# A change to a kernel

A Trainium2 kernel in raw Bass for eight cores. Each change is traced through the code before it is run; then its result is given, and at the end why.

## The inputs

From the reference program:

~~~python
D_MODEL = 1024
BATCH = 4
SEQ = 8192
DEPTH = 1
D_MIX = D_MODEL
D_POOL = D_MIX // 2
D_CONV = D_MIX - D_POOL
POOL_WINDOWS = (2, 4, 8, 16)
N_POOL_GROUPS = len(POOL_WINDOWS)
POOL_GROUP_W = D_POOL // N_POOL_GROUPS
CONV_WIDTH = 31
LN_EPS = 1e-5
DEEPNORM_ALPHA = (2.0 * DEPTH) ** 0.25
DEEPNORM_BETA = (8.0 * DEPTH) ** -0.25
IN_SPLITS = (D_POOL, D_POOL, 2 * D_CONV, D_CONV)
D_IN = sum(IN_SPLITS)
def setup_inputs(seed: int = 0) -> dict:
    key = jax.random.key(seed)
    ks = jax.random.split(key, 20)
    f32 = jnp.float32
    nrm = lambda k, shape, s: (jax.random.normal(k, shape, f32) * s)
    inputs = {
        "x": nrm(ks[0], (BATCH, SEQ, D_MODEL), 1.0),
        "c": nrm(ks[1], (BATCH, D_MODEL), 1.0),
        "w_ada": nrm(ks[2], (D_MODEL, 3 * D_MODEL), 0.5 * D_MODEL ** -0.5),
        "b_ada": nrm(ks[3], (3 * D_MODEL,), 0.01),
        "w_in": nrm(ks[4], (D_MODEL, D_IN), D_MODEL ** -0.5),
        "b_in": nrm(ks[5], (D_IN,), 0.01),
        "w_pool": nrm(ks[6], (N_POOL_GROUPS, POOL_GROUP_W, POOL_GROUP_W), DEEPNORM_BETA * POOL_GROUP_W ** -0.5),
        "b_pool": nrm(ks[7], (N_POOL_GROUPS, POOL_GROUP_W), 0.01),
        "ls_pool": 1.0 + nrm(ks[8], (D_POOL,), 0.02),
        "w_dw": nrm(ks[9], (CONV_WIDTH, 1, D_CONV), CONV_WIDTH ** -0.5),
        "b_dw": nrm(ks[10], (D_CONV,), 0.01),
        "ln_conv_g": 1.0 + nrm(ks[11], (D_CONV,), 0.02),
        "ln_conv_b": nrm(ks[12], (D_CONV,), 0.01),
        "w_pw": nrm(ks[13], (D_CONV, D_CONV), DEEPNORM_BETA * D_CONV ** -0.5),
        "b_pw": nrm(ks[14], (D_CONV,), 0.01),
        "w_out": nrm(ks[15], (D_MIX, D_MODEL), DEEPNORM_BETA * D_MIX ** -0.5),
        "b_out": nrm(ks[16], (D_MODEL,), 0.01),
        "ln_post_g": 1.0 + nrm(ks[17], (D_MODEL,), 0.02),
        "ln_post_b": nrm(ks[18], (D_MODEL,), 0.01),
    }
    return inputs
~~~

## The kernel

This version passes the check below. Parts that the changes do not touch are left out, as marked.

~~~python
import numpy as np
from contextlib import ExitStack
import concourse.bass as bass
import concourse.mybir as mybir
from concourse.bass_utils import run_bass_kernel_spmd
F32 = mybir.dt.float32
BF16 = mybir.dt.bfloat16
AF = mybir.ActivationFunctionType
ALU = mybir.AluOpType
AX = mybir.AxisListType
D = 1024
DIN = 2560
SEQ = 8192
NCORES = 8
TOK = 4096
TT = 512
NSUB = TT // 128
NT = TOK // TT
HL = 32
HU = 16
W = HU + TT
KW = 31
NPH = 8
NV = TT // NPH
# ... lines 25 to 31 left out
C_C, C_BIN, C_BPOOL, C_LS, C_LNG, C_LNB, C_BPW, C_MASK, C_INVC, C_BADA, C_BDW = (
    0, 8, 28, 32, 36, 40, 44, 48, 49, 113, 129)
NCOL = 129 + 32
SEMS = (
    "d_cols", "d_brow", "d_bout", "d_xin0", "d_xin1", "d_xin2", "d_xf0", "d_xf1",
    "d_l0", "d_l1", "d_l2", "d_l3", "d_stl0", "d_stl1", "d_stl2", "d_stl3",
    "d_f0", "d_f1", "d_f2", "d_f3", "d_st0", "d_st1", "d_st2", "d_st3",
    "d_wtab", "d_wa0", "d_wa1", "d_wa2", "d_wa3", "d_wa4", "d_wa5", "d_wa6", "d_wa7", "d_wg",
    "d_win0", "d_win1", "d_win2", "d_win3", "d_win4", "d_wpool", "d_wpw", "d_gpb", "d_wout",
# ... lines 41 to 49 stand in the diff
def pf_groups():
    order = [("mod", 0, 0)]
    for k in range(NT):
        b = k - 1
        order += [("sig", k, j) for j in range(4)]
        if k == 0:
            order += [("sigh", 0, j) for j in range(4)]
        order += [("a", k, j) for j in range(4)]
# ... lines 58 to 75 stand in the diff
            order += [("op", k, i) for i in range(8)]
    return order
def freed_by(key):
    kind, k, i = key
    if kind in ("u", "za", "sig", "zb"):
        return kind, 4 * k + i + 1
    if kind in ("uh", "sigh", "gate"):
        return kind, i + 1
    if kind == "ah":
# ... lines 85 to 98 left out
def build_nc():
    nc = bass.Bass("TRN2", target_bir_lowering=False)
    def din(name, shape):
        return nc.dram_tensor(name, shape, F32, kind="ExternalInput").ap()
    x = din("x", [HL + TOK, D])
    cols = din("cols", [128, NCOL])
    rows = din("rows", [2, 1024])
    wtab = din("wtab", [128, 32 * ND * NPH])
    gpb = din("gpb", [128, 2 * D])
    w_ada = din("w_ada", [D, 3 * D])
    w_in = din("w_in", [D, DIN])
    w_pool = din("w_pool", [4, 128, 128])
    w_pw = din("w_pw", [512, 512])
    w_out = din("w_out", [D, D])
    y = nc.dram_tensor("y", [TOK, D], F32, kind="ExternalOutput").ap()
    with ExitStack() as es:
# ... lines 115 to 118 left out
        S = {n: es.enter_context(nc.semaphore(n)) for n in SEMS}
        colt = sb("colt", [128, NCOL], F32)
        bprow = sb("bprow", [1, D], BF16)
        gpbt = sb("gpbt", [128, 2 * D], F32)
# ... lines 123 to 125 left out
        epst = sb("epst", [128, 1], F32)
# ... lines 127 to 133 left out
        wout = sb("wout", [128, 8, D], BF16)
        wpw = sb("wpw", [128, 4, 512], BF16)
        wpool = sb("wpool", [128, 4, 128], BF16)
# ... lines 137 to 142 left out
        xn = sb("xn", [128, NSUB, D], BF16)
# ... lines 144 to 150 left out
        rstd = sb("rstd", [128, NV], F32)
# ... lines 152 to 162 left out
        yb, ya, szb, sza, pooled, lnv, sig = [av(i) for i in range(7)]
# ... lines 164 to 170 left out
        csq = arena[:, 6, :].rearrange("p (g t) -> p g t", t=NV)
# ... lines 172 to 183 left out
        def col(c, n=1):
            return colt[:, c:c + n]
# ... lines 186 to 193 left out
        wg = fball[:].rearrange("p a b -> p (a b)").bitcast(BF16).rearrange("p (c n) -> p c n", n=D)
        gate = gpbt[:, 0:D]
        boutst = gpbt[0:1, D:2 * D]
# ... lines 197 to 204 left out
        def fslot(n):
            i = n - 4 * (NT - 1)
            if i < 0:
                r = n % NF
                return (fbuf[r], fst[r], fmv[r], fve[r], frs[r], fnm[r], "d_f%d" % r, 16 * (n // NF + 1),
                        "d_st%d" % r, n - NF if n >= NF else None)
            if i < 3:
                return xin[i][:], lst[i], lmv[i], lve[i], lrs[i], lnm[i], "d_l%d" % i, 16, "d_stl%d" % i, None
            return (ubuf[:].rearrange("p a b -> p (a b)")[:, 0:D], fst[3], fmv[3], fve[3], frs[3], fnm[3],
                    "d_l3", 16, "d_stl3", n - NF)
        def sp(e):
            def load_x(n):
                xt, _, _, _, _, _, sem, _, last = xslot(n)
                if last is not None:
                    e.wait_ge(S["xn"], last + 1)
# ... lines 220 to 224 left out
            def load_f(n):
                ft, _, _, _, _, _, sem, _, st, _ = fslot(n)
                i = n - 4 * (NT - 1)
                if i == 3:
                    e.wait_ge(S["pooled"], 4 * NT)
                elif i >= 0:
                    e.wait_ge(S["xn"], 4 * NT + 1)
                elif n >= NF:
                    e.wait_ge(S[st], 16 * (n // NF))
                else:
                    e.wait_ge(S["gmod"], 2)
                r0 = HL + n * 128
                e.dma_start(out=ft, in_=x[r0:r0 + 128, :]).then_inc(S[sem], 16)
            def store(n):
                ft, _, _, _, _, _, _, _, st, _ = fslot(n)
# ... lines 240 to 248 stand in the diff
                    e.wait_ge(S["vh"], 4)
                else:
                    e.wait_ge(S["halov"], k)
                    e.wait_ge(S["cv"], 4 * k)
                for q in range(NPH):
                    e.dma_start(out=v8[NC16 * q:NC16 * (q + 1)].rearrange("p g j t -> p g (j t)"),
                                in_=vsrc[:, q].rearrange("p j t -> p (j t)")).then_inc(S["d_v8"], 16)
            def to_channels(k):
                e.wait_ge(S["cnorm"], k + 1)
                for q in range(NPH):
                    e.dma_start(out=cnb[:, q].rearrange("p j t -> p (j t)"),
                                in_=cbf[NC16 * q:NC16 * (q + 1)].rearrange("p (g j) t -> p g (j t)", j=4)
                                ).then_inc(S["d_cn"], 16)
# ... lines 262 to 272 stand in the diff
                to_phases(k)
                if k + 1 < NT:
                    load_x(nx + 3)
                if b >= 1:
# ... lines 277 to 280 left out
                        load_f(4 * b + s)
                if k + 2 < NT:
                    for s in range(3):
                        load_x(nx + 4 + s)
# ... lines 285 to 290 stand in the diff
                if b >= 0:
                    store(4 * b)
                    store(4 * b + 1)
# ... lines 294 to 305 stand in the diff
                if n >= NB:
                    sem, count = freed_by(groups[n - NB])
                    e.wait_ge(S[sem], count)
                return pF[n % NB]
            def transposes(k, q):
                if q == 0:
                    e.wait_ge(S["xn"], 5 + 4 * k)
                    if k == 0:
                        e.wait_ge(S["hth"], 8)
                    if k == 1:
                        e.wait_ge(S["htr"], 8)
                if q >= 2:
                    if k == 0:
                        e.wait_ge(S["htr"], 2 * (q - 1))
                    else:
                        e.wait_ge(S["ht"], 8 * (k - 1) + 2 * (q - 1))
                for c in (2 * q, 2 * q + 1):
                    for s in range(NSUB):
                        ins = e.transpose(
                            out=pT[q % 2][:, (c % 2) * 512 + s * 128:(c % 2) * 512 + (s + 1) * 128],
                            in_=xn[:, s, c * 128:(c + 1) * 128], identity=ident[:])
                ins.then_inc(S["tr"], 1)
            def in_proj(kind, k, i, m):
                if k == 0:
                    e.wait_ge(S["htm"], 8)
                    e.wait_ge(S["d_win%d" % (m // 4)], 16)
                else:
                    e.wait_ge(S["ht"], 8 * k)
                bk = take(kind, k, i)
                for kc in range(8):
                    ins = e.matmul(bk[:], lhsT=win[:, kc, m * 128:(m + 1) * 128], rhs=hT[:, kc, :],
                                   start=(kc == 0), stop=(kc == 7))
                ins.then_inc(S["ip"], 1)
            def in_proj_halo(kind, i, m):
# ... lines 340 to 342 left out
                for kc in range(8):
                    ins = e.matmul(bk[:, 0:HL], lhsT=win[:, kc, m * 128:(m + 1) * 128], rhs=hTh[:, kc, :],
                                   start=(kc == 0), stop=(kc == 7))
                ins.then_inc(S["iph"], 1)
            def conv(k, i):
                if i == 0:
                    e.wait_ge(S["d_v8"], 128 * (k + 1))
                if k == 0:
                    e.wait_ge(S["wconv"], 2 * i + 2)
                bk = take("cv", k, i)
                for g in range(8):
                    gr = 8 * i + g
                    for d in range(ND):
                        ins = e.matmul(bk[:, g * NV:(g + 1) * NV], lhsT=wconv[:, gr, d, :],
                                       rhs=v8[:, gr // 4, gr % 4, NH - d:NH - d + NV],
                                       start=(d == 0), stop=(d == ND - 1))
                ins.then_inc(S["cv"], 1)
            def stats(k):
                e.wait_ge(S["cvo"], 4 * k + 4)
                bk = take("st", k, 0)
                for gr in range(32):
                    e.matmul(bk[:, 0:NV], lhsT=blk[:], rhs=cbf[:, gr, :], start=(gr == 0), stop=(gr == 31))
                e.wait_ge(S["csq"], 4 * k + 4)
                for gr in range(32):
                    ins = e.matmul(bk[:, NV:2 * NV], lhsT=blk[:], rhs=csq[:, gr, :],
                                   start=(gr == 0), stop=(gr == 31))
                ins.then_inc(S["st"], 1)
# ... lines 370 to 402 left out
            for c in range(8):
                ins = e.transpose(out=pT[0][:, c * HL:(c + 1) * HL], in_=xnh[:, c * 128:(c + 1) * 128],
# ... lines 405 to 412 left out
            for kc in range(8):
                e.wait_ge(S["d_wa%d" % kc], 16)
                for j in range(16):
                    ins = e.matmul(bk[:, j:j + 1], lhsT=wa[kc][:, j * 128:(j + 1) * 128],
                                   rhs=siluc16[:, kc:kc + 1], start=False, stop=(kc == 7 and j == 15))
            ins.then_inc(S["mod"], 1)
            for k in range(NT):
# ... lines 420 to 432 left out
                if k == 1:
                    e.wait_ge(S["rep"], 8)
                    e.wait_ge(S["d_wg"], 16)
                    for h in range(2):
                        bk = take("gate", 0, h)
                        for kc in range(8):
                            ins = e.matmul(bk[:], lhsT=rep[:, kc, :], rhs=wg[:, kc, h * 512:(h + 1) * 512],
                                           start=(kc == 0), stop=(kc == 7))
                        ins.then_inc(S["gmod"], 1)
                if k > 0:
                    pointwise(b)
                    for g in range(4):
# ... lines 445 to 461 stand in the diff
                    in_proj("za", k, j, 4 + j)
# ... lines 463 to 469 stand in the diff
                    out_proj(b, 1)
                    transposes(k + 1, 2)
                    transposes(k + 1, 3)
# ... lines 473 to 484 left out
        def act(e):
            def norm_x(n):
                xt, _, _, _, rs, nm, _, _, _ = xslot(n)
                np_ = HL if n == 0 else 128
                dst = xnh if n == 0 else xn[:, (n - 1) % 4, :]
                if n > 4:
                    e.wait_ge(S["tr"], 4 * ((n - 1) // 4))
                e.wait_ge(S["l_nm"], n + 1)
                e.activation(out=dst, in_=xt[0:np_, :], func=AF.Identity, bias=nm[0:np_, :],
                             scale=rs[0:np_, :]).then_inc(S["xn"], 1)
            def std_x(n):
                _, _, mv, ve_, _, _, _, _, _ = xslot(n)
                np_ = HL if n == 0 else 128
                e.wait_ge(S["l_mv"], n + 1)
                e.activation(out=ve_[0:np_, :], in_=mv[0:np_, 1:2], func=AF.Sqrt, bias=epst[0:np_, :],
                             scale=1.0).then_inc(S["l_ve"], 1)
            def h_out(k, c):
                e.wait_ge(S["tr"], 4 * k + c // 2 + 1)
                if c == 0:
                    e.wait_ge(S["ip"], 20 * k)
                e.activation(out=hT[:, c, :], in_=pT[(c // 2) % 2][:, (c % 2) * 512:(c % 2 + 1) * 512],
                             func=AF.Identity, bias=modcol[:, c:c + 1],
                             scale=modcol[:, 8 + c:9 + c]).then_inc(S["ht"], 1)
            def sig_out(k, j):
# ... lines 509 to 511 left out
                e.activation(out=sig[:, j, :], in_=bank("sig", k, j)[:], func=AF.Sigmoid, bias=col(C_BIN + 12 + j),
                             scale=1.0).then_inc(S["sig"], 1)
            def u_out(k, j):
# ... lines 515 to 517 left out
                e.activation(out=ubuf[:, j, HU:W], in_=bank("u", k, j)[:], func=AF.Identity, bias=col(C_BIN + j),
                             scale=1.0).then_inc(S["u"], 1)
            def square(k, i):
                e.wait_ge(S["cvo"], 4 * k + i + 1)
                e.activation(out=csq[:, 8 * i:8 * i + 8, :], in_=cbf[:, 8 * i:8 * i + 8, :],
                             func=AF.Square).then_inc(S["csq"], 1)
            def za_out(k, j):
                e.wait_ge(S["ip"], 20 * k + 12 + j + 1)
                if k > 0:
                    e.wait_ge(S["ya"], 4 * (k - 1) + j + 1)
                e.activation(out=sza[:, j, :], in_=bank("za", k, j)[:], func=AF.Silu, bias=col(C_BIN + 4 + j),
                             scale=1.0).then_inc(S["za"], 1)
            def zb_out(k, j):
                e.wait_ge(S["ip"], 20 * k + 16 + j + 1)
                if k > 0:
                    e.wait_ge(S["yb"], 4 * (k - 1) + j + 1)
                e.activation(out=szb[:, j, :], in_=bank("zb", k, j)[:], func=AF.Silu, bias=col(C_BIN + 16 + j),
                             scale=1.0).then_inc(S["zb"], 1)
            def std_c(k):
                e.wait_ge(S["var"], k + 1)
                e.activation(out=ve[:], in_=ve[:], func=AF.Sqrt, bias=epst[:], scale=1.0).then_inc(S["std"], 1)
            def lnv_out(k, j):
                e.wait_ge(S["d_cn"], 128 * (k + 1))
                e.activation(out=lnv[:, j, :].rearrange("p (q t) -> p q t", q=NPH), in_=cnb[:, :, j, :],
                             func=AF.Silu, bias=col(C_LNB + j),
                             scale=col(C_LNG + j)).then_inc(S["lnv"], 1)
            def final(n):
# ... lines 545 to 550 stand in the diff
            e.wait_ge(S["init"], 4)
            std_x(0)
            norm_x(0)
            std_x(1)
# ... lines 555 to 569 left out
            for k in range(NT):
                b = k - 1
                nx = 1 + 4 * (k + 1)
                more = k + 1 < NT
                sig_out(k, 0)
                sig_out(k, 1)
                if b >= 1:
                    final(4 * (b - 1) + 2)
                sig_out(k, 2)
                sig_out(k, 3)
                if k == 0:
                    for j in range(4):
                        e.wait_ge(S["iph"], j + 1)
                        e.activation(out=hsig[:, j, :], in_=bank("sigh", 0, j)[:, 0:HL], func=AF.Sigmoid,
# ... lines 584 to 590 stand in the diff
                    e.wait_ge(S["bmask"], 1)
                    for m in range(4):
# ... lines 593 to 618 stand in the diff
                za_out(k, 1)
                if more:
                    norm_x(nx + 3)
                za_out(k, 2)
                za_out(k, 3)
                zb_out(k, 0)
                std_c(k)
                for j in range(1, 4):
                    zb_out(k, j)
                if more:
# ... lines 629 to 632 left out
                    for c in range(4, 8):
                        h_out(k + 1, c)
                    for j in range(4):
                        lnv_out(k, j)
                else:
                    for j in range(4):
                        lnv_out(k, j)
                    final(4 * b)
                if b >= 0:
                    final(4 * b + 1)
# ... lines 643 to 650 stand in the diff
                count[0] += 1
                ins.then_inc(S["dchain"], 1)
            def chained():
                e.wait_ge(S["dchain"], count[0])
            def stats_x(n):
                xt, st, mv, _, _, _, sem, cnt, last = xslot(n)
                np_ = HL if n == 0 else 128
                e.wait_ge(S[sem], cnt)
                e.bn_stats(out=st[0:np_, 0, :], in_=xt[0:np_, 0:512])
                chain(e.bn_stats(out=st[0:np_, 1, :], in_=xt[0:np_, 512:1024]))
                if last is not None:
                    e.wait_ge(S["xn"], last + 1)
                chained()
                e.bn_aggr(out=mv[0:np_, :], in_=st[0:np_].rearrange("p a b -> p (a b)")).then_inc(S["l_mv"], 1)
            def nm_x(n):
                _, _, mv, ve_, rs, nm, _, _, _ = xslot(n)
                np_ = HL if n == 0 else 128
                if n < 5:
                    e.wait_ge(S["l_ve"], n + 1)
                    chain(e.reciprocal(out=rs[0:np_, :], in_=ve_[0:np_, :]))
                    chained()
                else:
                    e.wait_ge(S["l_rs"], n - 4)
                e.wait_ge(S["l_mv"], n + 1)
                e.scalar_tensor_tensor(out=nm[0:np_, :], in0=mv[0:np_, 0:1], scalar=-1.0,
                                       in1=rs[0:np_, :], op0=ALU.mult, op1=ALU.mult).then_inc(S["l_nm"], 1)
# ... lines 677 to 699 left out
                e.scalar_tensor_tensor(out=yak(k)[:, g, :], in0=bank("gl", k, g)[:], scalar=col(C_BPOOL + g),
                                       in1=sza[:, g, :], op0=ALU.add, op1=ALU.mult).then_inc(S["ya"], 1)
# ... lines 702 to 709 left out
            def pooled_out(k, g):
# ... lines 711 to 716 left out
                ins = e.scalar_tensor_tensor(out=pooled[:, g, :], in0=sums[:, HU:W], scalar=1.0 / w,
                                             in1=ubuf[:, g, HU:W], op0=ALU.mult, op1=ALU.subtract)
                if k == 0:
# ... lines 720 to 726 left out
                    ins = e.tensor_tensor(out=pooled[:, g, 0:16], in0=tmph[:, 0:16],
                                          in1=ubuf[:, g, HU:HU + 16], op=ALU.subtract)
                ins.then_inc(S["pooled"], 1)
            def conv_norm(k):
# ... lines 731 to 738 left out
                e.tensor_tensor(out=ve[:], in0=bk[:, NV:2 * NV], in1=ve[:], op=ALU.subtract).then_inc(S["var"], 1)
# ... lines 740 to 742 left out
                e.wait_ge(S["std"], k + 1)
                e.reciprocal(out=rstd[:], in_=ve[:]).then_inc(S["rstd"], 1)
                e.wait_ge(S["rstd"], k + 1)
                e.tensor_tensor(out=cbf[:], in0=cbf[:],
                                in1=rstd[:].unsqueeze(1).broadcast_to([128, 32, NV]),
                                op=ALU.mult).then_inc(S["cnorm"], 1)
            def residual(b, i):
                n, h = 4 * b + i // 2, i % 2
                ft, st, mv, _, _, _, sem, cnt, _, last = fslot(n)
                half = ft[:, h * 512:(h + 1) * 512]
                e.wait_ge(S["op"], 8 * b + i + 1)
                e.wait_ge(S[sem], cnt)
                e.scalar_tensor_tensor(out=half, in0=half, scalar=ALPHA, in1=bank("op", b, i)[:],
                                       op0=ALU.mult, op1=ALU.add).then_inc(S["opev"], 1)
                e.wait_ge(S["opev"], 8 * b + i + 1)
                ins = e.bn_stats(out=st[:, h, :], in_=half)
                if h == 1:
                    chain(ins)
                    chained()
                    if last is not None:
                        e.wait_ge(S["fin"], last + 1)
                    e.bn_aggr(out=mv, in_=st.rearrange("p a b -> p (a b)")).then_inc(S["f_mv"], 1)
            def nm_f(n):
                _, _, mv, _, rs, nm, _, _, _, _ = fslot(n)
                e.wait_ge(S["f_rs"], n + 1)
# ... lines 768 to 779 stand in the diff
                    e.wait_ge(S["gmod"], h + 1)
                    e.tensor_tensor(out=gate[:, h * 512:(h + 1) * 512], in0=bank("gate", 0, h)[:],
                                    in1=gate[:, h * 512:(h + 1) * 512], op=ALU.add).then_inc(S["gate"], 1)
                e.wait_ge(S["gate"], 2)
                e.wait_ge(S["d_bout"], 16)
                for h in range(2):
                    e.tensor_tensor(out=bprow[0:1, h * 512:(h + 1) * 512], in0=gate[0:1, h * 512:(h + 1) * 512],
                                    in1=boutst[0:1, h * 512:(h + 1) * 512], op=ALU.mult).then_inc(S["bprow"], 1)
# ... lines 788 to 799 stand in the diff
            e.memset(onesbf[:], 1.0).then_inc(S["init"], 1)
            e.memset(nhalf[:], -0.5).then_inc(S["init"], 1)
            e.memset(zcol[:], 0.0).then_inc(S["init"], 1)
            e.tensor_copy(out=blk[:].rearrange("p (a b) -> p a b", b=NC16), in_=blkf).then_inc(S["init"], 1)
            e.tensor_reduce(out=repi, in_=identf.rearrange("p (q c) -> p c q", c=NC16), axis=AX.X,
                            op=ALU.add).then_inc(S["repi"], 1)
            def conv_weights(i):
# ... lines 807 to 809 left out
                e.tensor_tensor(
                    out=wconv[:, 4 * i:4 * i + 4].rearrange("p g d (q c) -> p (g d q) c", c=NC16),
                    in0=wtabt[:, 160 * i:160 * (i + 1)].unsqueeze(2).broadcast_to([128, 160, NC16]),
                    in1=repi.unsqueeze(1).broadcast_to([128, 160, NC16]), op=ALU.mult).then_inc(S["wconv"], 1)
# ... lines 814 to 827 left out
            e.tensor_scalar(out=bmask[:], in0=col(C_BIN, 4), scalar1=col(C_MASK), scalar2=None,
                            op0=ALU.mult).then_inc(S["bmask"], 1)
            for i in range(3, 8):
                conv_weights(i)
            e.wait_ge(S["mod"], 1)
            e.tensor_tensor(out=modcol[:], in0=bank("mod", 0, 0)[:, 0:16], in1=col(C_BADA, 16),
                            op=ALU.add).then_inc(S["modcol"], 1)
            e.wait_ge(S["modcol"], 1)
            e.tensor_scalar(out=modcol[:, 8:16], in0=modcol[:, 8:16], scalar1=1.0, scalar2=None,
                            op0=ALU.add).then_inc(S["modcol"], 1)
            e.wait_ge(S["modcol"], 2)
            e.wait_ge(S["htr"], 8)
            for c in range(8):
                e.tensor_scalar(out=hT[:, c, :], in0=hT[:, c, :], scalar1=modcol[:, 8 + c:9 + c],
                                scalar2=modcol[:, c:c + 1], op0=ALU.mult, op1=ALU.add).then_inc(S["htm"], 1)
            e.wait_ge(S["hth"], 8)
            for c in range(8):
                e.tensor_scalar(out=hTh[:, c, :], in0=hTh[:, c, :], scalar1=modcol[:, 8 + c:9 + c],
                                scalar2=modcol[:, c:c + 1], op0=ALU.mult, op1=ALU.add).then_inc(S["htm"], 1)
            e.wait_ge(S["siluc"], 1)
            e.wait_ge(S["init"], 6)
            for c in range(8):
                e.tensor_scalar(out=rep[:, c, :], in0=onesbf[:], scalar1=siluc[:, c:c + 1], scalar2=None,
                                op0=ALU.mult).then_inc(S["rep"], 1)
            for k in range(NT):
# ... lines 853 to 866 stand in the diff
                if k == 0:
                    for j in range(4):
                        e.wait_ge(S["iph"], 4 + j + 1)
                        e.wait_ge(S["sigh"], j + 1)
                        if j > 0:
                            e.wait_ge(S["vh"], j)
                        chain(e.scalar_tensor_tensor(out=tmph[:], in0=bank("ah", 0, j)[:, 0:HL],
                                                     scalar=col(C_BIN + 8 + j), in1=hsig[:, j, :],
                                                     op0=ALU.add, op1=ALU.mult))
# ... lines 876 to 881 stand in the diff
                    gate_row()
                if b >= 0:
                    for mo in range(4):
# ... lines 885 to 911 stand in the diff
                    continue
                if more:
                    for i in range(8):
                        residual(b, i)
                        if i in (3, 5):
                            nm_f(4 * b + (i - 3) // 2)
                    nm_f(4 * b + 2)
                else:
# ... lines 920 to 924 left out
                    nm_f(4 * b + 1)
                    for g in range(4):
                        ya_out(k, g)
                    for i in range(4, 8):
                        residual(b, i)
                    nm_f(4 * b + 2)
# ... lines 931 to 944 stand in the diff
                count[0] += 1
                ins.then_inc(S["pchain"], 1)
            def chained():
                e.wait_ge(S["pchain"], count[0])
            def rs_x(n):
                _, _, mv, ve_, rs, _, _, _, _ = xslot(n)
                e.wait_ge(S["l_mv"], n + 1)
                chain(e.tensor_scalar(out=ve_, in0=mv[:, 1:2], scalar1=EPS, scalar2=None, op0=ALU.add))
                chained()
                e.tensor_tensor(out=rs, in0=ve_, in1=nhalf[:], op=ALU.pow).then_inc(S["l_rs"], 1)
            def rs_f(n):
                _, _, mv, ve_, rs, _, _, _, _, _ = fslot(n)
                e.wait_ge(S["f_mv"], n + 1)
                chain(e.tensor_scalar(out=ve_, in0=mv[:, 1:2], scalar1=EPS, scalar2=None, op0=ALU.add))
                chained()
                e.tensor_tensor(out=rs, in0=ve_, in1=nhalf[:], op=ALU.pow).then_inc(S["f_rs"], 1)
            def window_sums(k, g):
# ... lines 962 to 964 left out
                if 4 * k + g > 0:
                    e.wait_ge(S["pooled"], 4 * k + g)
                a, c = scr[0], scr[1]
                ins = e.tensor_tensor(out=a[:, 1:W], in0=src[:, 1:W], in1=src[:, 0:W - 1], op=ALU.add)
                if w >= 4:
                    chain(ins)
                    chained()
                    ins = e.tensor_tensor(out=c[:, 3:W], in0=a[:, 3:W], in1=a[:, 1:W - 2], op=ALU.add)
                if w >= 8:
                    chain(ins)
                    chained()
                    ins = e.tensor_tensor(out=a[:, 7:W], in0=c[:, 7:W], in1=c[:, 3:W - 4], op=ALU.add)
                if w >= 16:
                    chain(ins)
                    chained()
                    ins = e.tensor_tensor(out=c[:, 15:W], in0=a[:, 15:W], in1=a[:, 7:W - 8], op=ALU.add)
                ins.then_inc(S["wsum"], 1)
            def halo_u(k):
                e.wait_ge(S["pooled"], 4 * k)
                e.tensor_copy(out=ubuf[:, :, 0:HU], in_=ubuf[:, :, TT:TT + HU]).then_inc(S["halou"], 1)
            def halo_v(k):
                e.wait_ge(S["d_v8"], 128 * k)
                e.tensor_copy(out=vsrc[:, :, :, 0:NH], in_=vsrc[:, :, :, NV:NV + NH]).then_inc(S["halov"], 1)
            def affine(n):
                ft = fslot(n)[0]
                if n == 0:
                    e.wait_ge(S["d_gpb"], 16)
                e.wait_ge(S["fin"], n + 1)
                chain(e.tensor_tensor(out=ft, in0=ft, in1=gpbt[:, 0:D], op=ALU.mult))
                chained()
                e.tensor_tensor(out=ft, in0=ft, in1=gpbt[:, D:2 * D], op=ALU.add).then_inc(S["aff"], 1)
            e.dma_start(out=wtabt, in_=wtab[:, :]).then_inc(S["d_wtab"], 16)
            for kc in range(8):
                e.dma_start(out=wa[kc], in_=w_ada[kc * 128:(kc + 1) * 128, 0:2048]).then_inc(S["d_wa%d" % kc], 16)
                if kc == 1:
# ... lines 1000 to 1004 left out
                    chain(e.affine_select(out=blkf, in_=blkf, pattern=[[-NC16, NPH], [0, NC16]],
                                          compare_op=ALU.is_ge, fill=0.0, base=0, channel_multiplier=1))
                    chained()
                    e.affine_select(out=blkf, in_=blkf, pattern=[[NC16, NPH], [0, NC16]],
                                    compare_op=ALU.is_ge, fill=0.0, base=NC16 - 1,
                                    channel_multiplier=-1).then_inc(S["identf"], 1)
            for g in (3, 2, 0, 1, 4):
# ... lines 1012 to 1017 stand in the diff
                more = k + 1 < NT
                if b >= 1:
                    rs_f(4 * (b - 1) + 3)
                if more:
                    if k == 0:
                        e.wait_ge(S["init"], 4)
                    rs_x(nx)
                if b >= 1:
                    affine(4 * (b - 1) + 2)
                if more:
                    rs_x(nx + 1)
                if b >= 1:
                    affine(4 * (b - 1) + 3)
# ... lines 1031 to 1053 stand in the diff
                    halo_v(k + 1)
                if k == 1:
                    e.wait_ge(S["fold"], 8)
                    e.wait_ge(S["bprow"], 2)
                    e.dma_start(out=gpbt[:], in_=gpb[:, :]).then_inc(S["d_gpb"], 16)
                if b >= 0:
                    rs_f(4 * b)
                    rs_f(4 * b + 1)
                    affine(4 * b)
                    rs_f(4 * b + 2)
                    affine(4 * b + 1)
            b = NT - 1
# ... lines 1066 to 1077 stand in the diff
            block.vector(dve)
            block.gpsimd(pool)
            block.sync(sp)
    return nc
_NC_CACHE = {}
def _pack_inputs(inp, core):
    b, half = core // 2, core % 2
# ... lines 1085 to 1112 left out
    rows = np.stack([b_ada[2048:3072], np.asarray(inp["b_out"], f32)])
# ... lines 1114 to 1135 left out
        b, half = i // 2, i % 2
        out[b, half * TOK:(half + 1) * TOK] = res.results[i]["y"]
    return out
~~~

## The check

Each version is built for the chip and then run in the instruction-level simulator with its race detector on. The run must end, and the outputs must be finite and agree with the reference within bounds. A version can fail by a data race, a semaphore race, a deadlock, NaN or inf, wrong values, a read of memory that it has not written, or a refusal by the build. The simulator fills memory that was never written with NaN and refuses most reads of bytes that still belong to an earlier tile.

## Change 1, to the kernel above

~~~diff
--- before.py
+++ after.py
@@ -41,9 +41,9 @@
     "d_v8", "d_cn",
     "trh", "tr", "mod", "gmod", "iph", "ip", "cv", "st", "pw", "gl", "op",
     "siluc", "l_ve", "xn", "hth", "htr", "ht", "uh", "u", "za", "sigh", "sig", "zb",
-    "csq", "std", "lnv", "fin",
+    "csq", "std", "lnv", "f_std", "fin",
     "init", "repi", "wconv", "bmask", "modcol", "rep", "gate", "bprow", "fold", "htm", "l_mv", "l_nm",
-    "pooled", "cvo", "var", "rstd", "cnorm", "vh", "v", "yb", "ya", "opev", "f_mv", "f_nm", "affd",
+    "pooled", "cvo", "var", "rstd", "cnorm", "vh", "v", "yb", "ya", "opev", "f_mv", "f_nm", "timesg", "affd",
     "dchain",
     "identf", "l_rs", "halou", "halov", "wsum", "f_rs", "aff", "pchain",
 )
@@ -58,18 +58,16 @@
         if k == 0:
             order += [("ah", 0, j) for j in range(4)]
             order += [("uh", 0, j) for j in range(4)]
-            order += [(kind, 0, j) for kind in ("u", "za", "zb", "cv") for j in range(4)]
-            order += [("st", 0, 0)]
-            continue
         if k == 1:
             order += [("gate", 0, 0), ("gate", 0, 1)]
-        order += [("pw", b, j) for j in range(4)] + [("gl", b, j) for j in range(4)]
+        if k > 0:
+            order += [("pw", b, j) for j in range(4)] + [("gl", b, j) for j in range(4)]
         order += [(kind, k, j) for kind in ("u", "cv", "za") for j in range(4)]
         order += [("st", k, 0)]
         order += [("zb", k, j) for j in range(4)]
-        if k < NT - 1:
+        if 0 < k < NT - 1:
             order += [("op", b, i) for i in range(8)]
-        else:
+        elif k > 0:
             order += [("op", b, i) for i in range(4)]
             order += [("pw", k, j) for j in range(4)] + [("gl", k, j) for j in range(4)]
             order += [("op", b, i) for i in range(4, 8)]
@@ -240,9 +238,12 @@
                 i = n - 4 * (NT - 1)
                 if i < 2:
                     e.wait_ge(S["aff"], n + 1)
+                    e.dma_start(out=y[n * 128:(n + 1) * 128, :], in_=ft).then_inc(S[st], 16)
                 else:
-                    e.wait_ge(S["affd"], i - 1)
-                e.dma_start(out=y[n * 128:(n + 1) * 128, :], in_=ft).then_inc(S[st], 16)
+                    for h in range(2):
+                        e.wait_ge(S["affd"], 2 * (i - 2) + h + 1)
+                        e.dma_start(out=y[n * 128:(n + 1) * 128, h * 512:(h + 1) * 512],
+                                    in_=ft[:, h * 512:(h + 1) * 512]).then_inc(S[st], 16)
             def to_phases(k):
                 e.wait_ge(S["v"], 4 * k + 4)
                 if k == 0:
@@ -262,11 +263,10 @@
             e.dma_start(out=colt[:], in_=cols[:, :]).then_inc(S["d_cols"], 16)
             for n in range(5):
                 load_x(n)
-            e.wait_ge(S["mod"], 1)
+            e.wait_ge(S["d_win3"], 16)
+            e.wait_ge(S["d_win2"], 16)
             for n in range(5, 8):
                 load_x(n)
-            e.dma_start(out=gate, in_=rows[0:1, :].broadcast_to([128, D])).then_inc(S["d_brow"], 16)
-            e.dma_start(out=boutst, in_=rows[1:2, :]).then_inc(S["d_bout"], 16)
             for k in range(NT):
                 b = k - 1
                 nx = 1 + 4 * (k + 1)
@@ -285,6 +285,9 @@
                 if k == NT - 1:
                     for s in range(3):
                         load_f(4 * k + s)
+                if k == 0:
+                    e.dma_start(out=gate, in_=rows[0:1, :].broadcast_to([128, D])).then_inc(S["d_brow"], 16)
+                    e.dma_start(out=boutst, in_=rows[1:2, :]).then_inc(S["d_bout"], 16)
                 to_channels(k)
                 if k == NT - 1:
                     load_f(4 * k + 3)
@@ -294,12 +297,12 @@
             b = NT - 1
             store(4 * (b - 1) + 2)
             store(4 * (b - 1) + 3)
-            for s in range(4):
+            for s in (0, 2, 1, 3):
                 store(4 * b + s)
             for r in range(NF):
                 e.wait_ge(S["d_st%d" % r], 16 * (NT - 1))
             for r in range(4):
-                e.wait_ge(S["d_stl%d" % r], 16)
+                e.wait_ge(S["d_stl%d" % r], 16 if r < 2 else 32)
         def pe(e):
             def take(kind, k, i):
                 n = place[kind, k, i]
@@ -445,17 +448,6 @@
                         group_linear(b, g)
                 for j in range(4):
                     in_proj("u", k, j, j)
-                if k == 0:
-                    for j in range(4):
-                        in_proj("za", k, j, 4 + j)
-                    for j in range(4):
-                        in_proj("zb", k, j, 16 + j)
-                    for i in range(4):
-                        conv(k, i)
-                    for q in range(4):
-                        transposes(1, q)
-                    stats(k)
-                    continue
                 for i in range(4):
                     conv(k, i)
                 for j in range(4):
@@ -463,7 +455,10 @@
                 stats(k)
                 for j in range(4):
                     in_proj("zb", k, j, 16 + j)
-                if k < NT - 1:
+                if k == 0:
+                    for q in range(4):
+                        transposes(1, q)
+                elif k < NT - 1:
                     transposes(k + 1, 0)
                     transposes(k + 1, 1)
                     out_proj(b, 0)
@@ -545,6 +540,10 @@
                 ft, _, _, _, rs, nm, _, _, _, _ = fslot(n)
                 e.wait_ge(S["f_nm"], n + 1)
                 e.activation(out=ft, in_=ft, func=AF.Identity, bias=nm, scale=rs).then_inc(S["fin"], 1)
+            def std_f(i):
+                _, _, mv, ve_, _, _, _, _, _, _ = fslot(4 * (NT - 1) + i)
+                e.wait_ge(S["f_mv"], 4 * (NT - 1) + i + 1)
+                e.activation(out=ve_, in_=mv[:, 1:2], func=AF.Sqrt, bias=epst[:], scale=1.0).then_inc(S["f_std"], 1)
             e.wait_ge(S["d_cols"], 16)
             e.activation(out=siluc[:], in_=col(C_C, 8), func=AF.Silu).then_inc(S["siluc"], 1)
             e.activation(out=siluc16[:], in_=col(C_C, 8), func=AF.Silu).then_inc(S["siluc"], 1)
@@ -584,7 +583,7 @@
                                      bias=col(C_BIN + 12 + j), scale=1.0).then_inc(S["sigh"], 1)
                 if b >= 1:
                     final(4 * (b - 1) + 3)
-                if more:
+                if more and k > 0:
                     norm_x(nx)
                     norm_x(nx + 1)
                 if k == 0:
@@ -593,26 +592,15 @@
                         e.wait_ge(S["iph"], 8 + m + 1)
                         e.activation(out=ubuf[:, m, 0:HU], in_=bank("uh", 0, m)[:, HL - HU:HL], func=AF.Identity,
                                      bias=bmask[:, m:m + 1], scale=col(C_MASK)).then_inc(S["uh"], 1)
+                    norm_x(nx)
                 u_out(k, 0)
                 if more:
-                    norm_x(nx + 2)
+                    norm_x(nx + 1 if k == 0 else nx + 2)
                 u_out(k, 1)
                 u_out(k, 2)
                 u_out(k, 3)
                 if k == 0:
-                    for j in range(4):
-                        za_out(k, j)
-                    for j in range(4):
-                        zb_out(k, j)
-                    for i in range(4):
-                        square(k, i)
-                    norm_x(nx + 3)
-                    for c in range(8):
-                        h_out(k + 1, c)
-                    std_c(k)
-                    for j in range(4):
-                        lnv_out(k, j)
-                    continue
+                    norm_x(nx + 2)
                 for i in range(4):
                     square(k, i)
                 za_out(k, 0)
@@ -643,8 +631,12 @@
             b = NT - 1
             final(4 * (b - 1) + 2)
             final(4 * (b - 1) + 3)
-            for s in range(4):
-                final(4 * b + s)
+            std_f(0)
+            final(4 * b)
+            std_f(1)
+            final(4 * b + 1)
+            std_f(2)
+            std_f(3)
         def dve(e):
             count = [0]
             def chain(ins):
@@ -768,12 +760,24 @@
                 e.wait_ge(S["f_mv"], n + 1)
                 e.scalar_tensor_tensor(out=nm, in0=mv[:, 0:1], scalar=-1.0, in1=rs,
                                        op0=ALU.mult, op1=ALU.mult).then_inc(S["f_nm"], 1)
-            def last_affine(n):
-                ft = fslot(n)[0]
-                e.wait_ge(S["fin"], n + 1)
-                chain(e.tensor_tensor(out=ft, in0=ft, in1=gpbt[:, 0:D], op=ALU.mult))
-                chained()
-                e.tensor_tensor(out=ft, in0=ft, in1=gpbt[:, D:2 * D], op=ALU.add).then_inc(S["affd"], 1)
+            def rs_last(i):
+                _, _, _, ve_, rs, _, _, _, _, _ = fslot(4 * (NT - 1) + i)
+                e.wait_ge(S["f_std"], i + 1)
+                e.reciprocal(out=rs, in_=ve_).then_inc(S["f_rs"], 1)
+            def last_times_g(i):
+                ft, _, mv, _, _, _, _, _, _, _ = fslot(4 * (NT - 1) + i)
+                e.wait_ge(S["f_mv"], 4 * (NT - 1) + i + 1)
+                e.scalar_tensor_tensor(out=ft, in0=ft, scalar=mv[:, 0:1], in1=gpbt[:, 0:D],
+                                       op0=ALU.subtract, op1=ALU.mult).then_inc(S["timesg"], 1)
+            def last_plus_b(i):
+                ft, _, _, _, rs, _, _, _, _, _ = fslot(4 * (NT - 1) + i)
+                e.wait_ge(S["f_rs"], 4 * (NT - 1) + i + 1)
+                e.wait_ge(S["timesg"], i - 1)
+                for h in range(2):
+                    half = ft[:, h * 512:(h + 1) * 512]
+                    e.scalar_tensor_tensor(out=half, in0=half, scalar=rs,
+                                           in1=gpbt[:, D + h * 512:D + (h + 1) * 512],
+                                           op0=ALU.mult, op1=ALU.add).then_inc(S["affd"], 1)
             def gate_row():
                 e.wait_ge(S["d_brow"], 16)
                 for h in range(2):
@@ -788,12 +792,9 @@
             def fold(kc):
                 if kc == 0:
                     e.wait_ge(S["d_wout"], 16 * 8)
-                if kc < 4:
-                    ins = e.scalar_tensor_tensor(out=wout[:, kc, :], in0=wout[:, kc, :], scalar=col(C_LS + kc),
-                                                 in1=gate, op0=ALU.mult, op1=ALU.mult)
-                else:
-                    ins = e.tensor_tensor(out=wout[:, kc, :], in0=wout[:, kc, :], in1=gate, op=ALU.mult)
-                ins.then_inc(S["fold"], 1)
+                e.scalar_tensor_tensor(out=wout[:, kc, :], in0=wout[:, kc, :],
+                                       scalar=col(C_LS + kc) if kc < 4 else 1.0,
+                                       in1=gate, op0=ALU.mult, op1=ALU.mult).then_inc(S["fold"], 1)
             e.wait_ge(S["identf"], 4)
             e.tensor_copy(out=ident[:], in_=identf).then_inc(S["init"], 1)
             e.memset(epst[:], EPS).then_inc(S["init"], 1)
@@ -853,14 +854,14 @@
                 b = k - 1
                 nx = 1 + 4 * (k + 1)
                 more = k + 1 < NT
-                if more:
+                if more and k > 0:
                     stats_x(nx)
                     stats_x(nx + 1)
                 if b >= 1:
                     nm_f(4 * (b - 1) + 3)
                 glu(k, 0)
                 glu(k, 1)
-                if more:
+                if more and k > 0:
                     nm_x(nx)
                 glu(k, 2)
                 glu(k, 3)
@@ -876,6 +877,9 @@
                         chained()
                         e.tensor_scalar(out=vsrc[:, :, j, 0:NH], in0=phases(tmph[:]), scalar1=col(C_MASK),
                                         scalar2=None, op0=ALU.mult).then_inc(S["vh"], 1)
+                    stats_x(nx)
+                    stats_x(nx + 1)
+                    nm_x(nx)
                 if more:
                     nm_x(nx + 1)
                 if k == 1:
@@ -885,27 +889,35 @@
                         yb_out(b, mo)
                     for g in range(4):
                         ya_out(b, g)
+                if k == 1:
+                    fold(0)
+                    fold(1)
                 if more:
                     stats_x(nx + 2)
                     nm_x(nx + 2)
-                    stats_x(nx + 3)
-                if k == 1:
-                    fold(0)
-                    fold(1)
+                    if k > 0:
+                        stats_x(nx + 3)
                 pooled_out(k, 0)
                 conv_out(k, 0)
                 conv_out(k, 1)
                 if k == 1:
                     fold(2)
-                if more:
+                if more and k > 0:
                     nm_x(nx + 3)
                 pooled_out(k, 1)
                 conv_out(k, 2)
                 conv_out(k, 3)
+                if k == 0:
+                    stats_x(nx + 3)
+                    nm_x(nx + 3)
+                if k == 1:
+                    fold(3)
+                    fold(4)
+                    fold(5)
                 pooled_out(k, 2)
                 if k == 1:
-                    for kc in range(3, 8):
-                        fold(kc)
+                    fold(6)
+                    fold(7)
                 conv_norm(k)
                 pooled_out(k, 3)
                 if k == 0:
@@ -931,14 +943,22 @@
                     residual(k, 0)
                     residual(k, 1)
                     nm_f(4 * b + 3)
-                    for i in range(2, 8):
-                        residual(k, i)
-                        if i in (3, 5):
-                            nm_f(4 * k + (i - 3) // 2)
-                    nm_f(4 * k + 2)
-                    nm_f(4 * k + 3)
-                    last_affine(4 * k + 2)
-                    last_affine(4 * k + 3)
+                    residual(k, 2)
+                    rs_last(0)
+                    nm_f(4 * k)
+                    residual(k, 3)
+                    residual(k, 4)
+                    rs_last(1)
+                    nm_f(4 * k + 1)
+                    residual(k, 5)
+                    last_times_g(2)
+                    residual(k, 6)
+                    rs_last(2)
+                    last_plus_b(2)
+                    residual(k, 7)
+                    last_times_g(3)
+                    rs_last(3)
+                    last_plus_b(3)
         def pool(e):
             count = [0]
             def chain(ins):
@@ -1012,6 +1032,15 @@
                 e.dma_start(out=win[:, :, g * 512:(g + 1) * 512],
                             in_=w_in[:, g * 512:(g + 1) * 512].rearrange("(k p) n -> p k n", p=128)
                             ).then_inc(S["d_win%d" % g], 16)
+            e.dma_start(out=wpw[:], in_=w_pw.rearrange("(k p) n -> p k n", p=128)).then_inc(S["d_wpw"], 16)
+            e.dma_start(out=wpool[:], in_=w_pool.rearrange("g c d -> c g d")).then_inc(S["d_wpool"], 16)
+            e.wait_ge(S["xn"], 5)
+            e.dma_start(out=wg, in_=w_ada[:, 2048:3072].rearrange("(k p) n -> p k n", p=128)
+                        ).then_inc(S["d_wg"], 16)
+            e.wait_ge(S["mod"], 1)
+            for kc in range(8):
+                e.dma_start(out=wout[:, kc, :],
+                            in_=w_out[kc * 128:(kc + 1) * 128, :]).then_inc(S["d_wout"], 16)
             for k in range(NT):
                 b = k - 1
                 nx = 1 + 4 * (k + 1)
@@ -1031,23 +1060,15 @@
                 if k == 0:
                     e.wait_ge(S["uh"], 4)
                     e.wait_ge(S["wconv"], 8)
+                    rs_x(nx + 2)
                 window_sums(k, 0)
-                if k == 0:
-                    e.wait_ge(S["d_v8"], 128)
-                    e.dma_start(out=wpw[:], in_=w_pw.rearrange("(k p) n -> p k n", p=128)).then_inc(S["d_wpw"], 16)
-                    e.dma_start(out=wpool[:], in_=w_pool.rearrange("g c d -> c g d")).then_inc(S["d_wpool"], 16)
-                    e.wait_ge(S["xn"], 5)
-                    e.dma_start(out=wg, in_=w_ada[:, 2048:3072].rearrange("(k p) n -> p k n", p=128)
-                                ).then_inc(S["d_wg"], 16)
-                    e.wait_ge(S["mod"], 1)
-                    for kc in range(8):
-                        e.dma_start(out=wout[:, kc, :],
-                                    in_=w_out[kc * 128:(kc + 1) * 128, :]).then_inc(S["d_wout"], 16)
-                if more:
+                if more and k > 0:
                     rs_x(nx + 2)
                     rs_x(nx + 3)
                 window_sums(k, 1)
                 window_sums(k, 2)
+                if k == 0:
+                    rs_x(nx + 3)
                 window_sums(k, 3)
                 if more:
                     halo_u(k + 1)
@@ -1066,12 +1087,8 @@
             rs_f(4 * (b - 1) + 3)
             affine(4 * (b - 1) + 2)
             affine(4 * (b - 1) + 3)
-            rs_f(4 * b)
-            rs_f(4 * b + 1)
             affine(4 * b)
             affine(4 * b + 1)
-            rs_f(4 * b + 2)
-            rs_f(4 * b + 3)
         with nc.Block() as block:
             block.tensor(pe)
             block.scalar(act)
~~~

### Trace

1. The hunks in order:
- SEMS gains `f_std` and `timesg`.
- `pf_groups`: k=0 now runs u, cv, za, st, zb.
- SP `store`: the last two tiles go out in halves on `affd`.
- SP start: loads 5 to 7 wait on `d_win3`/`d_win2`, not `mod`; the gate and boutst loads move behind `load_x` of k=0.
- SP tail: store order 0, 2, 1, 3, and 32 for two `d_stl` waits.
- PE: the k=0 special block goes, and `transposes(1, q)` follow zb.
- ACT: `std_f`, the k=0 norm order, the k=0 special block goes, the tail.
- DVE: `rs_last`, `last_times_g`, `last_plus_b`, `fold`, the stats order, the fold places, the tail.
- Pool: wpw, wpool, wg and wout loads move before the loop; `rs_x` places change; the last four `rs_f` go.

2. Does the bank order agree with PE? The k=0 list is mod 0, sig 1-4, sigh 5-8, a 9-12, ah 13-16, uh 17-20, u 21-24, cv 25-28, za 29-32, st 33, zb 34-37. PE issues u, conv, za, `stats(k)`, zb: the same order. Counts on `ip` stay 8+j, 12+j and 16+j, as `za_out` and `zb_out` expect. For k=7, `elif k > 0` keeps the old tail list. Agreement holds.

3. Can k=0 deadlock? NB is left out; two banks hold pT, so six is the natural trial. Then cv0 needs uh2, cv2 needs u0, za0 needs u2, za2 needs cv0, st needs cv2, zb0 needs cv3, zb1 needs za0. ACT runs uh, norm 5, u0, norm 6, u1-u3, norm 7, squares, za0, za1, norm 8, za2, za3, zb0, `std_c`, zb1-3, then the h_outs.
- Norms 5 and 6 need DVE `nm_x`, placed after the vh loop. Pool's `rs_x(5)` and `rs_x(6)` need `l_mv` 6 and 7, which `stats_x(5)` and `stats_x(6)` give.
- Norm 7 needs Pool's `rs_x(7)`, which needs uh 4, wconv 8 and `l_mv` 8. None of them needs any u or square; DVE runs `stats_x(7)` before `pooled_out(k, 0)`.
- Norm 8 needs `rs_x(8)`, after `window_sums(k, 2)`, which waits `pooled` 2. DVE has done `pooled_out(0, 1)` and conv_out 0-3 before `stats_x(8)`. Conv needs only `d_v8`, wconv and the uh and u banks, so no ring closes.
- `stats(0)` needs csq 4; the squares precede za on ACT, and cvo 4 precedes `stats_x(8)`.
- `transposes(1, q)` wait `xn` 9, and for q≥2 `ht` 2 and 4. ACT reaches h_out after zb3, and `h_out(1, 0)` wants ip 20, reached.

4. Does SP block? After `to_phases(0)`, `load_x(8)` and three more loads wait on `xn` up to norm 8 if three xin slots rotate (the slot map is left out). Norm 8 needs nothing from `to_channels(0)`, which stands behind these loads. The gate load then precedes `to_channels(0)`; `lnv_out` is the last ACT work of k=0. No cycle.

5. Lines 629-632 on ACT are now reached with k=0, b=-1. If they held an unguarded `final(4*b)`, n would be -4. They are left out; the printed `if b >= 0:` before `final(4*b + 1)` shows the guarding style, and four lines fit an h_out loop plus a guarded final. Nothing printed shows a fault.

6. Do the earlier loads overwrite something live? Loads 5-7 lost the `mod` wait. If `wa` shared bytes with xin, PE could still be reading them. The first x loads use sems `d_xin0..2` and `d_xf0..1`, and they and `wa` are loaded at the start with no mutual wait, so sharing would already race. `load_x` keeps its own `xn` wait.
The gate load comes after the `v` 4 wait; v needs in_proj, which needs `htm`, `modcol` and `mod`, so `mod` is still implied.
wg keeps `xn` 5 and wout keeps `mod` 1. wpw and wpool lost the `d_v8`, uh and wconv waits. They are plain `sb` tensors; views over them would be in left-out lines, and none is printed. Pool blocking on `mod` is harmless: `mod` needs the `wa` loads, issued earlier.

7. fold: `scalar=1.0` with mult and gate is the same product. fold(0..7) stay in order. Pool waits `fold` 8 after `window_sums(1, 3)`, which needs pooled 3; fold 6 and 7 come after `pooled_out(2)` and need nothing from Pool, so gpbt is replaced only after gate's last reader.

8. `f_rs` now has two incrementing engines. Pool's last is `rs_f(27)`, giving 28. DVE waits 28 in `nm_f(4 * b + 3)` (b=6, n=27) before `rs_last(0)`. Thus 29 to 32 are DVE's alone, ordered after all of Pool's; no wait can be met by the other engine's increment.

9. Tail order. ACT: final 26, 27, std_f(0) on `f_mv` 29, final 28 on `f_nm` 29, std_f(1), final 29, std_f(2), std_f(3). DVE: residuals 0, 1 give `f_mv` 29; nm_f(27); `rs_last(0)` needs `f_std` 1, available since final 27 has its nm; nm_f(28). Residual 3 gives 30; `rs_last(1)` follows final 28; nm_f(29). Residual 5 gives 31; `rs_last(2)` needs final 29, whose nm is done. Residual 7 gives 32; `rs_last(3)` closes. Every wait looks backward.

10. Tail memory. For i=3 the slot is fve[3], frs[3], shared with tile 27 if NF is 4. `rs_last(3)` writes frs[3] after `f_std` 4, which follows final(27) on ACT, the queue the Trainium skill's PSUM page calls strict FIFO. fve[3] was read by Pool's `rs_f(27)`, finished before DVE passed 28. For i<3, lrs was last read by norm_x on ACT, earlier in that same queue.
`last_times_g` reads ft after `f_mv`, and `last_plus_b` waits `timesg` 1 then 2 and `f_rs` 31 then 32. The Trainium skill's VectorE page says DRAIN does not make a same-engine read after write safe; these waits supply it. gpbt was landed before Pool's affine(0), far ahead of `rs_f(27)`, which DVE has observed. (x−mean)·g·rs + b is the layer norm.

11. Stores wait `affd` 1, 2, 3, 4; half 0 goes out while half 1 is written, disjoint bytes. Two increments of 16 on `d_stl2` and `d_stl3` are met only by a wait for the full 32. `aff` 29 and 30 come from Pool's affine(28) and affine(29) on fin 29 and 30.

12. Weighing: no printed line fails. The riskiest new access is DVE's own increments of `f_rs` in the tail, closed by `e.wait_ge(S["f_rs"], n + 1)` in nm_f(27). The remaining doubt is overlapping views in left-out lines, for the early weight loads. The forecast is a pass.

Verdict before the run: it passes the check (chance of passing: 79 in 100).

### Result

The version passed the check. It also gave the right result on a Trainium2 chip.

## Why change 1 passed

A near version deadlocked:

~~~text
DeadlockException: Deadlock detected!
simulate(): machine quiescent with 5 timeline(s) still parked — deadlock:
  Core 0: DVE waits for PL, PL waits for DVE.
  Core 0: DVE is stuck at I-6057 (EventSemaphore, just before kernel.py:709): wsum (Sem204) is 1 and must be >= 2. PL I-7561 (TensorTensor, kernel.py:992) would add 1, but comes 8 instructions after I-7553, where PL is stuck; 30 more instructions would add to it.
  Core 0: PL is stuck at I-7553 (EventSemaphore, just before kernel.py:972): l_mv (Sem183) is 8 and must be >= 9. DVE I-6074 (BNStatsAggregate, kernel.py:656) would add 1, but comes 17 instructions after I-6057, where DVE is stuck; 24 more instructions would add to it.
[cut]
~~~

From that version to this one:

~~~diff
--- before.py
+++ after.py
@@ -1063,10 +1063,11 @@
                     rs_x(nx + 2)
                 window_sums(k, 0)
-                if more:
-                    if k > 0:
-                        rs_x(nx + 2)
+                if more and k > 0:
+                    rs_x(nx + 2)
                     rs_x(nx + 3)
                 window_sums(k, 1)
                 window_sums(k, 2)
+                if k == 0:
+                    rs_x(nx + 3)
                 window_sums(k, 3)
                 if more:
~~~

The easiest place to break is Pool's `rs_x(nx + 3)` at k=0, which is `rs_x(8)` and waits for `l_mv` 9. DVE gives that count in `stats_x(nx + 3)`, which now stands after `pooled_out(k, 1)` and `conv_out(k, 3)`.

In the near version only `rs_x(nx + 2)` stood under `if k > 0:`. `rs_x(8)` therefore ran between `window_sums(k, 0)` and `window_sums(k, 1)`. The message shows Pool waiting for `l_mv` 9 at 8, and DVE waiting for `wsum` 2 at 1, in `pooled_out(0, 1)`, whose `scalar_tensor_tensor` is line 709 there. Each needed count lies behind the other engine's wait.

This version puts `if k == 0: rs_x(nx + 3)` after `window_sums(k, 2)`. That call's wait, `e.wait_ge(S["pooled"], 4 * k + g)`, is for 2, and `pooled_out(0, 1)` gives it before `stats_x(8)`.

The place has a lower limit too. `nm_x(8)` waits for `l_rs` 4 ahead of `pooled_out(k, 2)`, and `window_sums(0, 3)` waits for `pooled` 3, so `rs_x(8)` must precede `window_sums(0, 3)`; the reverse order was not run.

The rule comes from the code and the message: two in-order queues must not each wait on a count issued behind the other's wait.

The trace in hindsight. The forecast was right. Step 3 decided it: it put `rs_x(8)` after `window_sums(k, 2)` and found `pooled` 2 and `stats_x(8)` reachable. It did not test the lower limit, that `nm_x(8)` blocks DVE ahead of `pooled_out(k, 2)`.

Step 7 is false in one number: `window_sums(1, 3)`, "which needs pooled 3". The wait is `4 * k + g` = 4·1 + 3 = 7; its conclusion stands.

Steps 3 (six banks), 4 (slot rotation), 5 (left-out lines) and 6 (sharing inferred from semaphore names) rested on unprinted lines. The pass settles the doubts over overlapping views and an unguarded `final` for the simulator, and the right result on a chip stands beside it.

To carry over. When statistics move later on one in-order queue, recheck where their consumer sits on the other queue: it must come after the work that the producer waits for ahead of them, and before any wait that needs output which the producer issues behind its own wait for that consumer.
